# A change to a kernel

A Trainium2 kernel in raw Bass. Each change is traced through the code before it is run; then its result is given, and at the end why.

## The inputs

From the reference program:

~~~python
D_MODEL = 1024
BATCH = 1
SEQ = 1024
DEPTH = 1
DEC_BATCH = 8
DEC_SEQ = 4
PAST_LEN = 8192
PAGE_SIZE = 128
MIX_WIDTH = D_MODEL
POOL_WIDTH = MIX_WIDTH // 2
CONV_WIDTH = MIX_WIDTH - POOL_WIDTH
POOL_WINDOWS = (2, 4, 8, 16)
N_POOL_GROUPS = len(POOL_WINDOWS)
POOL_GROUP = POOL_WIDTH // N_POOL_GROUPS
POOL_STATE = max(POOL_WINDOWS) - 1
CONV_KERNEL = 31
CONV_STATE = CONV_KERNEL - 1
N_IN = POOL_WIDTH + 2 * CONV_WIDTH
PEER_HEADS = 8
PEER_KEY_DIM = 256
PEER_HALF = PEER_KEY_DIM // 2
N_KEYS = 128
N_EXPERTS = N_KEYS * N_KEYS
PEER_TOPK = 16
PEER_BLOCK = 128
N_MOD = 6
EPS = 1e-6
kernel_name = 'hybrid_pool_conformer_peer_adaln_step'
_drawn_inputs = setup_inputs
def setup_inputs(seed: int = 0) -> dict:
    key = jax.random.key(seed)
    ks = jax.random.split(key, 24)
    f32 = jnp.float32
    nrm = lambda k, shp, s: (jax.random.normal(k, shp, f32) * s).astype(f32)
    D = D_MODEL
    return {
        'x_prompt': nrm(ks[0], (BATCH, SEQ, D), 1.0),
        'x_sample': nrm(ks[1], (DEC_BATCH, DEC_SEQ, D), 1.0),
        'state_pool': nrm(ks[2], (DEPTH, DEC_BATCH, POOL_STATE, POOL_WIDTH), 1.0),
        'state_conv': nrm(ks[3], (DEPTH, DEC_BATCH, CONV_STATE, CONV_WIDTH), 0.5),
        'c_prompt': nrm(ks[4], (BATCH, D), 1.0),
        'c_sample': nrm(ks[5], (DEC_BATCH, D), 1.0),
        'w_ada': nrm(ks[6], (DEPTH, D, N_MOD * D), 0.5 * D ** -0.5),
        'b_ada': nrm(ks[7], (DEPTH, N_MOD * D), 0.02),
        'g_norm1': 1.0 + nrm(ks[8], (DEPTH, D), 0.05),
        'g_norm2': 1.0 + nrm(ks[9], (DEPTH, D), 0.05),
        'w_in': nrm(ks[10], (DEPTH, D, N_IN), D ** -0.5),
        'b_in': nrm(ks[11], (DEPTH, N_IN), 0.02),
        'w_pool': nrm(ks[12], (DEPTH, N_POOL_GROUPS, POOL_GROUP, POOL_GROUP), POOL_GROUP ** -0.5),
        'pool_scale': 1.0 + nrm(ks[13], (DEPTH, POOL_WIDTH), 0.1),
        'conv_w': nrm(ks[14], (DEPTH, CONV_KERNEL, 1, CONV_WIDTH), CONV_KERNEL ** -0.5),
        'conv_b': nrm(ks[15], (DEPTH, CONV_WIDTH), 0.02),
        'ln_g': 1.0 + nrm(ks[16], (DEPTH, CONV_WIDTH), 0.05),
        'ln_b': nrm(ks[17], (DEPTH, CONV_WIDTH), 0.02),
        'w_out': nrm(ks[18], (DEPTH, MIX_WIDTH, D), MIX_WIDTH ** -0.5),
        'b_out': nrm(ks[19], (DEPTH, D), 0.02),
        'w_query': nrm(ks[20], (DEPTH, D, PEER_HEADS * PEER_KEY_DIM), D ** -0.5),
        'sub_keys': nrm(ks[21], (DEPTH, PEER_HEADS, 2, N_KEYS, PEER_HALF), PEER_HALF ** -0.5),
        'u_table': nrm(ks[22], (DEPTH, N_EXPERTS, D), D ** -0.5),
        'v_table': nrm(ks[23], (DEPTH, N_EXPERTS, D), PEER_HEADS ** -0.5),
        'g_final': 1.0 + nrm(jax.random.fold_in(key, 99), (D,), 0.05),
    }
def setup_inputs(seed=0):
    import zlib
    import numpy as np
    out = dict(_drawn_inputs(seed))
    spreads = {}
    factors = {'g_norm2': 4.178,
     'b_in': 2.816,
     'pool_scale': 2.735,
     'conv_b': 8.0,
     'ln_g': 6.482,
     'ln_b': 21.447,
     'b_out': 6.887}
    for name, (base, spread) in spreads.items():
        noise = np.random.default_rng([zlib.crc32(name.encode()), seed]).standard_normal(out[name].shape)
        drawn = base * np.exp(spread * noise) if base else spread * noise
        out[name] = __import__('jax').numpy.asarray(drawn.astype(out[name].dtype))
    for name, factor in factors.items():
        out[name] = (out[name] * factor).astype(out[name].dtype)
    return out
~~~

## The kernel

This version passes the check below. Parts that the changes do not touch are left out, as marked.

~~~python
from contextlib import ExitStack
import concourse.bass as bass
from concourse import mybir
F32 = mybir.dt.float32
U32 = mybir.dt.uint32
ALU = mybir.AluOpType
ACT = mybir.ActivationFunctionType
AX = mybir.AxisListType.X
P = 128
D = 1024
KC = D // P
T = 1024
NB = T // P
NS = 8
TS = 4
S = NS * TS
NT = T + S
NR = 1 + NS
G = 4
WIN = [2, 4, 8, 16]
PS = 15
CK = 31
CS = CK - 1
GW = G * P
EPS = 1e-6
H = 8
K = 16
NKEY = 128
HALF = 512
CH = 4
NCH = P // CH
LAG = NCH // 2
V_LAG = LAG + 1
NSG = S // 4
PARTS = 4
PK = H * K // PARTS
PIECES = 6
HK2 = H * K // 2
NU = 6
NV = 5
RING = 3
LAST = NB - 1
SB = NB
GROUPS = [[0, 1], [2, 3, 4], [5, 6, 7, SB]]
# ... lines 45 to 51 stand in the diff
NSLOT = (NPP + 1) * NCH
DENSE = [[2, 3]]
DENSE_OF = {b: (r, q) for r, bs in enumerate(DENSE) for q, b in enumerate(bs)}
NDB = 2
DT = NDB * P
NTILE = NKEY + NDB
W_LAG = 4
VD_LAG = 6
NROUND = NKEY + VD_LAG
UNIT = 4
NUNIT = DT // UNIT
STOK = 16
NSTAGE = DT // STOK
IC = 8
NCHUNK = NKEY // IC
NUD, NVD, NGE = 4, 6, 4
MAXP = 3 * P
MAXN = MAXP + S
W_IN, W_OUT, W_Q = (2, 1, 0), (0, 1), (0, 1, 2, 3)
HK = KC // 2
def group_tiles(g):
    out = [("in", g, m, h) for m in range(3) for h in range(2)]
    out += [("out", g, n, i, h) for n in range(len(PASSES[g])) for i in range(2) for h in range(2)]
    return out + [("q", g, q, h) for q in range(PARTS) for h in range(2)]
HEAD = [t for t in group_tiles(0) if t[0] == "in"]
TAIL = [t for t in group_tiles(0) if t[0] != "in"]
TILES = [("ada", n, h) for n in range(4) for h in range(2)] + HEAD + [("ada", n, h) for n in range(4, 10) for h in range(2)]
TILES += TAIL + [("ada", n, h) for n in (10, 11) for h in range(2)]
FIRST = len(TILES)
PLACE = [0, 1, 2, 3, 4, 5, 6, 7] + [8, 10, 0, 1, 2, 3] + [6, 9, 8, 10, 0, 1, 2, 3, 6, 9, 8, 10]
PLACE += [0, 1, 2, 3] + [10, 8, 0, 1, 2, 3, 10, 0] + [1, 2, 3, 10]
for g_ in range(1, NG):
    TILES += group_tiles(g_)
TILE_NO = {t: i for i, t in enumerate(TILES)}
PLACE += [i % 2 for i in range(len(TILES) - FIRST)]
NTH = [sum(1 for j in range(i) if PLACE[j] == PLACE[i]) for i in range(len(TILES))]
BEFORE = [max([j for j in range(i) if PLACE[j] == PLACE[i]], default=None) for i in range(len(TILES))]
OUT_NO = {t: i for i, t in enumerate(t for t in TILES if t[0] == "out")}
Q_NO = {t: i for i, t in enumerate(t for t in TILES if t[0] == "q")}
def rows(b):
    return P if b < NB else S
SCORES = [(0, 0), (1, 0), (2, 0), (0, 1), (1, 1), (2, 1), (3, 0), (3, 1)]
SCORES += [(part, b) for bs in GROUPS[1:] for part in range(PARTS) for b in bs]
SCORE_NO = {x: i for i, x in enumerate(SCORES)}
TOPS = [(part, b) for b in range(NB + 1) for part in range(PARTS)]
TOP_NO = {x: i for i, x in enumerate(TOPS)}
def query_steps(g):
    out = []
    for part in range(PARTS):
        bs = GROUPS[g]
        out += [("q", part, b, 0) for b in bs] + [("q", part, bs[0], 1)]
        for a, b in zip(bs, bs[1:]):
            out += [("q", part, b, 1), ("s", part, a)]
        out.append(("s", part, bs[-1]))
    return out
def first_piece(b):
    return 0 if b < 2 else 2
def top_steps(todo):
    out = []
    for i, x in enumerate(todo):
        was = todo[i - 1:i]
        out += [("top", *x, j) for j in range(first_piece(x[1]), 1)] + [("exp", *w) for w in was]
        out += [("top", *x, j) for j in range(max(1, first_piece(x[1])), 3)] + [("nrm", *w) for w in was]
        half = [(w[1], w[0] // 2) for w in was if w[0] % 2 and w != (1, SB) and w[1] in POS_OF]
        out += [("turn", *h) for h in half] + [("turned", *h) for h in half] + [("top", *x, i) for i in (3, 4, 5)]
    b = todo[-1][1]
    if b in DENSE_OF:
        return out + [("gap", 1), ("exp", *todo[-1]), ("gap", 1), ("nrm", *todo[-1])]
    return out + [("gap", 1), ("exp", *todo[-1]), ("turn", b, 1), ("turned", b, 1), ("gap", 1), ("nrm", *todo[-1])]
def mixer_steps(g):
    bs = GROUPS[g]
    out = [("state",), ("gap", 1)] if SB in bs else []
    for i, b in enumerate(bs):
        out += ([("gap", 1)] if i >= 2 else []) + [("xn", b)] + ([("gap", 1)] if i == 1 else []) + [("x", a) for a in bs[i - 1:i]]
    out += [("gap", 1), ("x", bs[-1])]
    out += [("gap", 1)] if SB in bs else []
    out += [("in", g, m, h, c) for m in range(3) for h in range(2) for c in range(G)] + [("box", g)]
    out += [("conv", g, c, i) for c in range(G) for i in range(4)]
    out += [("pool", g, c) for c in range(G)]
    out += [("mean", g), ("gap", 1), ("centre", g), ("square", g), ("gap", 1), ("var", g), ("silu", g), ("gap", 1)]
    for n, bl in enumerate(PASSES[g]):
        out += [("out", b, n, i, h) for i in range(2) for h in range(2) for b in bl]
        out += [("gap", 1)] + [("add", b) for b in bl if b != SB]
        out += [("gap", 2), ("add", SB)] if SB in bl else []
        out += [("gap", 1)] + [("norm", b) for b in bl if b != SB]
        out += [("gap", 1)] + [("turn2", b) for b in bl if b != SB]
        if SB in bl:
            out += [("gap", 2), ("norm", SB), ("gap", 1), ("turn2", SB)]
    return out
COST = {"state": 3, "x": 1.5, "mean": 2.7, "var": 2.7, "out": 3.6, "turn2": 2, "q": 3.8, "s": 1.2, "state_out": 2}
COST_BLOCK = {"in": 0.88, "conv": 1.77, "pool": 0.45}
def lay_out():
    slots = [[] for _ in range(NSLOT)]
    load = [0] * len(slots)
    scored = {}
    def cost(i):
        if i[0] in COST_BLOCK:
            return COST_BLOCK[i[0]] * sum(rows(b) for b in GROUPS[i[1]]) / P
        return COST.get(i[0], 0) / (2 if i[0] == "q" and i[2] == SB else 1)
    def fill(items, at, room):
        last = at
        for i in items:
            if i[0] == "gap":
# ... lines 155 to 161 stand in the diff
                at += 1
            slots[at].append(i)
# ... lines 164 to 172 stand in the diff
        at, last = float(s0), s0
        for i in items:
            if i[0] == "gap":
                at = max(at, last + i[1])
                continue
            if i[0] == "top" and i[3] == first_piece(i[2]) and i[1:3] in scored:
                at = max(at, scored[i[1:3]] + 1)
            last = int(at)
            if i[0] == "turn" and (last - V_LAG) % LAG > LAG - 6:
                last = at = last + LAG - (last - V_LAG) % LAG
            slots[last].append(i)
            if i[0] == "top":
                step, left = max(s1 - at, 1) / n, PIECES - 1 - i[3]
                if i[1] == 0 and left and i[2] in POS_OF:
                    step = min(step, max(NCH * POS_OF[i[2]] - 4 - at, 0) / left) if i[2] else step
                at += step
                n -= 1
        return last
    at = 5
    for g in range(1, NG):
        steps = mixer_steps(g) + [("gap", 1)] + query_steps(g)
        if SB in GROUPS[g]:
            steps += [("state_out", s) for s in range(4)]
        at = fill(steps, at, ROOM[g])
    spread(top_steps([(part, 0) for part in range(1, PARTS)]), 0, 18)
    slots[5] += [("exp", 0, 0), ("nrm", 0, 0)]
    last = 0
# ... lines 200 to 207 stand in the diff
    at = max(s for s, todo in enumerate(steps) if any(x[0] not in pieces for x in todo)) + 2
    ends = []
    for r, bs in enumerate(DENSE):
        at = max(at, max(s for s, todo in enumerate(steps) if ("nrm", PARTS - 1, bs[-1]) in todo) + 2)
        slots[at] += [("numbers", r, q) for q in range(NDB)]
        for u in range(NUNIT):
            slots[at + u // GEN_UNITS[r]].append(("unit", r, u))
# ... lines 215 to 222 stand in the diff
    slots = [[] for _ in range(NSLOT)]
    taken = {NCH * (p + 1) + V_LAG: ("row", p) for p in range(NPP)}
    for r, at in enumerate(ends):
        for q in range(NDB):
            while any(abs(at - s) < 3 for s in taken):
                at += 1
            taken[at] = ("dense", r, q)
    for s in sorted(taken):
        slots[s].append(taken[s])
    order = [taken[s] for s in sorted(taken)] + [("row", NPP)]
    return slots, order
def build(nc, x_prompt, x_sample, state_pool, state_conv, c_prompt, c_sample, w_ada, b_ada, g_norm1, g_norm2,
          w_in, b_in, w_pool, pool_scale, conv_w, conv_b, ln_g, ln_b, w_out, b_out, w_query, sub_keys,
          u_table, v_table, g_final, y_prompt, y_sample, pool_prompt, conv_prompt, pool_sample, conv_sample):
    x1_dram = nc.dram_tensor("x1_scratch", [NT, D], F32, kind="Internal").ap()
    h2_dram = nc.dram_tensor("h2_scratch", [NB + 1, P, D], F32, kind="Internal").ap()
    mod_dram = nc.dram_tensor("mod_scratch", [12, P, P], F32, kind="Internal").ap()
    g_dram = [nc.dram_tensor(f"gates_scratch{r}", [NDB, NCHUNK, P, P // STOK, IC, STOK], F32, kind="Internal").ap() for r in range(len(DENSE))]
    with ExitStack() as ctx:
        def sb(name, shape, dt=F32):
            return ctx.enter_context(nc.sbuf_tensor(name, shape, dt))
        def sem(name):
            return ctx.enter_context(nc.semaphore(name))
        ps = [ctx.enter_context(nc.psum_tensor(f"bank{i}", [P, HALF], F32)) for i in range(8)]
        acc = ps[0:2]
        PAIR = ((2, 3), (4, 5))
        PROJ = (4, 5, 2, 3)
        ident = sb("ident", [P, P])
        mean_w = sb("mean_w", [P, P])
        ones1 = sb("ones1", [1, P])
        eps_c = sb("eps_c", [P, 1])
        sel = sb("sel", [P, S])
        iota = sb("iota", [P, K])
        inv = sb("inv", [P, G, 16])
        par = sb("par", [P, 36])
        bi, cb, lg, lb, psc, g1t = (par[:, a:z] for a, z in ((0, 12), (12, 16), (16, 20), (20, 24), (24, 28), (28, 36)))
        cw = sb("cw", [P, CK, G])
        modt = sb("modt", [P, 2, KC, NR])
        keyt = sb("keyt", [P, 2 * H, NKEY])
        wpn = sb("wpn", [P, G, P])
        wpw = sb("wpw", [P, G, P])
        gt1 = sb("gt1", [P, D])
        mod2 = sb("mod2", [P, 4, D])
        S2, A2, GT2 = range(3)
        gfin = mod2[:, 3]
        wring = sb("wring", [P, 2, HK, HALF])
        hbuf = sb("hbuf", [P, KC * MAXN])
        h1t = hbuf[:, :].rearrange("p (k n) -> p k n", k=KC)
        sq, rs = h1t[:, 0:G], h1t[:, G]
        bout = hbuf[0:1, KC * MAXN - D:KC * MAXN]
        mixt = sb("mixt", [P, 2 * G, MAXN])
        h2t = [hbuf[:, i * D:(i + 1) * D].rearrange("p (k t) -> p k t", k=KC) for i in range(3)]
        h2t.append(hbuf[:, 3 * D:3 * D + KC * S].rearrange("p (k t) -> p k t", k=KC))
        st_out = hbuf[0:S, 0:4 * GW].rearrange("p (s n) -> p s n", s=4)
        new_rows = hbuf[:, 4 * GW:4 * GW + 2 * G * S].rearrange("p (a g t) -> p a g t", a=2, g=G)
        BX = PS - 1
        box_a = mixt[:, 0:G, 0:BX + MAXP]
        box_b = hbuf[:, 0:3 * (BX + MAXP)].rearrange("p (g n) -> p g n", g=3)
        BS0, BS1 = 3 * (BX + MAXP), 3 * (BX + MAXP) + G * NS * (BX + TS)
        box_as = hbuf[:, BS0:BS1].rearrange("p (g b n) -> p g b n", g=G, b=NS)
        box_bs = hbuf[:, BS1:BS1 + 3 * NS * (BX + TS)].rearrange("p (g b n) -> p g b n", g=3, b=NS)
        zc = sb("zc", [P, G, CS + MAXP])
        zp = sb("zp", [P, G, PS + MAXP])
        zcs = sb("zcs", [P, G, NS, CS + TS])
        zps = sb("zps", [P, G, NS, PS + TS])
        dring = sb("dring", [P, 8, P])
        xr = sb("xr", [P, 2, D])
        sst = sb("sst", [P, 2, 4])
        nst = sb("nst", [P, 2, 4])
        u_ring = sb("u_ring", [P, NU, D])
        v_ring = sb("v_ring", [P, NV + 1, D])
        h2 = sb("h2", [P, 2, D])
        y = sb("y", [P, D])
        scratch = sb("scratch", [P, D])
        st = sb("st", [P, 6])
        qt = sb("qt", [P, 2, 4, P])
        s_mem = sb("s_mem", [P, 4, 4, NKEY])
        tops = sb("tops", [P, PARTS, 2, 4 * K])
        work = sb("work", [P, 2 * K * K])
        comb, comb_rep, s_rep = work[:, 0:K * K], work[:, K * K:2 * K * K], work[:, K * K:K * K + NKEY]
# ... lines 303 to 420 left out
        END_BLOCK = [POS[x[1]] if x[0] == "row" else DENSE[x[1]][x[2]] for x in END_ORDER]
        SPREAD_AT = (0, 1)
        def dots_before(s):
            return sum(1 for todo in dense[:s] for x in todo if x[0] == "round" and 0 <= x[2] - NDB - 1 < NKEY)
        def turns_before(s):
            return sum(1 for todo in steps[:s] for x in todo if x[0] == "turn")
        turned = [sum(1 for s_ in range(V_LAG + LAG * i) for step in steps[s_] if step[0] == "turn") for i in range(2 * NPP)]
        turned.append(2 * NPP + 1)
        def halves(s):
            return min(max((s - V_LAG) // LAG + 1, 0), 2 * NPP) + (s >= NPP * NCH + NSG + 2)
        def v_chunk(s):
            return divmod(s - V_LAG, NCH) if 0 <= s - V_LAG < NPP * NCH else None
# ... lines 433 to 442 left out
        TOP_MEM = {2: 4, 3: 0, 4: 1, 5: 2, 6: 3, 7: 4, SB: 0}
        def best(part, b):
# ... lines 445 to 447 left out
            m = tops[:, part] if q == 4 else s_mem[:, q].rearrange("p a m -> p (a m)").rearrange("p (r v k) -> p r v k", r=PARTS, v=2)[:, part]
# ... lines 449 to 454 left out
        def h2_cols(b):
            return h2t[3] if b == SB else h2t[GROUPS[GROUP_OF[b]].index(b)]
# ... lines 457 to 460 left out
        def prompt_cols(g):
            return P * sum(1 for b in GROUPS[g] if b < NB)
# ... lines 463 to 477 left out
        for bs in GROUPS:
            XUSE += ([("state", 0), ("state", 1)] if SB in bs else []) + [("x", b) for b in bs] + [("x1", b) for b in bs]
        XNO = {use: i for i, use in enumerate(XUSE)}
        transfers = [[] for _ in range(NSLOT)]
        for s_, todo in enumerate(steps):
            for step in todo:
# ... lines 484 to 486 left out
                elif kind == "x":
                    transfers[s_].append(("xr", XNO["x", step[1]] + 2))
                elif kind == "in" and step[2:] == (2, 1, G - 1):
                    transfers[s_].append(("bout", step[1]))
                elif kind == "add":
                    transfers[s_ + 1].append(("x1", step[1]))
                    if step[1] == LAST:
                        transfers[s_ + 1].append(("gt1",))
                elif kind == "norm":
                    transfers[s_ + 2].append(("h2", step[1]))
                    if step[1] == LAST:
                        transfers[s_ + 2].append(("mod2",))
                elif kind == "turn2" and step[1] < LAST:
                    transfers[s_ + 1].append(("xr", XNO["x1", step[1]] + 2))
                elif kind == "state_out":
                    transfers[s_ + 1].append(("state", step[1]))
        transfers[12].append(("mod",))
# ... lines 504 to 534 left out
        def _(sp):
# ... lines 536 to 539 left out
            def xr_load(i):
# ... lines 541 to 559 left out
                else:
                    src = x_prompt[0, b * P:(b + 1) * P, :] if b < NB else x_sample.rearrange("b t d -> (b t) d")
# ... lines 562 to 575 left out
            def h2_load(p):
                b = POS[p]
# ... lines 578 to 597 left out
            def ud_load(r, t):
# ... lines 599 to 601 left out
                else:
                    sp.wait_ge(h2_ps, NB + 1)
                    sp.wait_ge(x1_ready, NB + 1)
                    sp.wait_ge(s_ps, len(SCORES))
                    for i in range(2):
                        sp.wait_ge(x1_stored[i], 16 * (NB // 2 + 1 - i))
                        sp.wait_ge(h2_stored[i], 16 * (NB // 2 - i))
                if t < NDB:
                    b = DENSE[r][t]
# ... lines 611 to 615 left out
            def vd_load(r, i):
# ... lines 617 to 622 left out
                if n == 0:
                    sp.wait_ge(s_used, PARTS * (NB - 1))
# ... lines 625 to 637 left out
            def dense_transfers(*step):
# ... lines 639 to 648 left out
                elif kind == "round":
# ... lines 650 to 659 left out
            def sample_gt1():
                sp.wait_ge(x1_ready, NB)
                for r in range(NS):
                    mod_row(sp, gt1[r * TS:(r + 1) * TS, :], 2, 1 + r, TS, gt1s_in)
            def sample_mod2():
                sp.wait_ge(h2_ready, NB)
# ... lines 666 to 725 left out
            for s, todo in enumerate(transfers):
                for t in todo:
# ... lines 728 to 743 left out
                p = s // NCH
                for step in dense[s]:
                    dense_transfers(*step)
                if s % NCH == NCH - 2 and 0 < p < NPP:
                    h2_load(p + 1)
                for end in ends[s - 1] if s else []:
                    f = END_NO[end]
                    y_store(f)
                    if f < NB - 1:
                        y_load(f + 1)
            sp.wait_ge(x1_stored[SB % 2], 16 * (SB // 2 + 1))
# ... lines 755 to 758 left out
            sp.wait_ge(y_ready, NB + 1)
            for j in range(TS):
                sp.dma_start(y_sample[:, j, :], y[j * S:j * S + NS, :]).then_inc(y_stored, 16)
            sp.wait_ge(y_stored, NB * 16 + TS * 16)
            sp.wait_ge(st_stored, 16 * (4 + 2 * NS))
        @block.gpsimd
        def _(pool):
# ... lines 766 to 816 left out
            def u_fetch(b, k):
                n = b * P + k
                if k % PK == 0:
                    if b < NPP:
                        pool.wait_ge(found, TOP_NO[k // PK, POS[b]] + 1)
# ... lines 822 to 849 left out
            for p in range(NPP + 1):
                for c in range(NCH):
# ... lines 852 to 854 left out
                    if v_chunk(p * NCH + c):
                        b, vc = v_chunk(p * NCH + c)
                        for j in range(CH):
                            v_fetch(b, vc * CH + j)
# ... lines 859 to 865 left out
        def _(act):
            act.wait_ge(c_in, 32)
            act.activation(csil, csil, ACT.Silu).then_inc(csil_ready, 1)
            def diagonals(g, c, q):
                if g == NG - 1 and c == 0 and q == 0:
                    act.wait_ge(s_used, PARTS * len(GROUPS[1]))
# ... lines 872 to 881 left out
            def x_columns(b):
                act.wait_ge(xt_ps, b + 1)
                t0, n = cols(b)
                for k in range(KC):
                    if b < NB:
                        last = act.activation(h1t[:, k, t0:t0 + n], ps[pair(b)[k // 4]][:, k % 4 * P:(k % 4 + 1) * P], ACT.Identity,
                                              bias=modt[:, 0, k, 0:1], scale=modt[:, 1, k, 0:1])
                if b == SB:
# ... lines 890 to 936 left out
            def h2_columns(b):
                act.wait_ge(h2_ps, b + 1)
                for h in range(2 if b < NB else 0):
                    last = act.activation(h2_cols(b)[:, 4 * h:4 * h + 4, :], ps[pair(b)[h]][:, :].rearrange("p (a t) -> p a t", a=4), ACT.Copy)
                if b == SB:
# ... lines 942 to 949 left out
            def take_scores(part, b):
                act.wait_ge(s_ps, SCORE_NO[part, b] + 1)
                if SCORE_NO[part, b] >= 2 * PARTS + 2:
                    act.wait_ge(s_used, SCORE_NO[part, b] - 2 * PARTS - 1)
# ... lines 954 to 990 left out
            def gates_taken(r, q):
# ... lines 992 to 995 left out
                else:
                    act.wait_ge(mix_ps, NB + 1)
# ... lines 998 to 1015 left out
            def unit_out(r, u):
# ... lines 1017 to 1019 left out
                if n == 0:
                    act.wait_ge(h2_ready, NB + 1)
# ... lines 1022 to 1046 left out
            def dense_step(*step):
                if step[0] == "numbers":
                    gates_taken(*step[1:])
                elif step[0] == "unit":
                    second_keys(*step[1:])
                elif step[0] == "last":
                    unit_out(step[1], NUNIT - 1)
                else:
                    dense_round(*step[1:])
# ... lines 1056 to 1102 left out
            for part, b in SCORES[:2 * PARTS]:
# ... lines 1104 to 1108 left out
            for p in range(NPP + 1):
                for c in range(NCH):
                    if v_chunk(p * NCH + c):
                        b, vc = v_chunk(p * NCH + c)
                        h, i = divmod(vc, LAG)
# ... lines 1114 to 1120 left out
                    for end in ends[p * NCH + c]:
                        fin_root(END_NO[end])
                    for step in dense[p * NCH + c]:
                        dense_step(*step)
# ... lines 1125 to 1128 left out
                    for step in steps[p * NCH + c]:
# ... lines 1130 to 1174 left out
            fin_root(NB)
        @block.vector
        def _(dve):
# ... lines 1178 to 1206 left out
            def sample_columns():
                t0, n = cols(SB)
                dve.wait_ge(xt_taken, SB + 1)
# ... lines 1210 to 1222 left out
            def glu(g, c):
# ... lines 1224 to 1228 left out
                if SB in GROUPS[g]:
# ... lines 1230 to 1234 left out
            def boxes(g):
                dve.wait_ge(hp_ready, g * G + G)
                todo = [(box_a, box_b, zp, BX + prompt_cols(g))]
                if SB in GROUPS[g]:
                    todo.append((box_as, box_bs, zps, BX + TS))
                for a, b, z, n in todo:
# ... lines 1241 to 1276 left out
            def add_x(b):
# ... lines 1278 to 1280 left out
                if b < NB:
# ... lines 1282 to 1292 left out
            def norm(b):
                n = rows(b)
                x, h = xr_at("x1", b)[0:n], norm_tile(b)
                if b < NB:
# ... lines 1297 to 1319 left out
            def key_top(part, b, i):
                vals, idx = best(part, b)
# ... lines 1322 to 1328 left out
            def pair_top(part, b, j):
                vals = best(part, b)[0]
# ... lines 1331 to 1343 left out
            def piece(part, b, i):
# ... lines 1345 to 1352 left out
                elif i == 2:
                    if b < 2:
                        key_top(part, b, 3)
                    if (part, b) == (PARTS - 1, 0):
                        dve.drain().then_inc(s0_used, 1)
                    dve.tensor_copy(sif[:, :, :], best(part, b)[1])
# ... lines 1359 to 1365 left out
                elif i == 4:
                    if part == 0 and DENSE_OF.get(b, (0, 0))[0]:
# ... lines 1368 to 1382 left out
            def normalise(part, b):
# ... lines 1384 to 1390 left out
                if b in DENSE_OF and part == PARTS - 1:
# ... lines 1392 to 1394 left out
            def transposed_numbers(b, h):
                p = POS_OF[b]
                if b < NB:
# ... lines 1398 to 1411 left out
            def dots(b, c, j0, j1):
                if c == 0 and j0 == 0:
                    if b >= 2:
                        dve.wait_ge(h2_in, 16 * (b - 1 if b < NPP else NPP - 2 + P // S))
                for j in range(j0, j1):
# ... lines 1417 to 1444 left out
            def dense_step(*step):
                if step == ("numbers", 0, 0):
                    for a in range(P // K):
                        dve.tensor_scalar(iota_e[:, a * K:(a + 1) * K], iota[:, :], float(a * K), None, ALU.add)
                    dve.memset(one_c, 1.0)
                    dve.drain().then_inc(const_e_ready, 1)
                elif step[0] == "unit":
                    first_keys(*step[1:])
                elif step[0] == "round":
                    dense_weights(*step[1:])
            def weigh(b, h):
                if b < NPP:
                    dve.wait_ge(gel_ready, PARTS * b + 2 * h + 2)
# ... lines 1458 to 1462 left out
                else:
                    dve.wait_ge(gel_ready, PARTS * NPP + 1)
# ... lines 1465 to 1475 left out
            def finish(end):
                f = END_NO[end]
                dve.wait_ge(gfin_in, 16)
                dve.wait_ge(gt2_in, 16 if f < NB else 16 * (1 + TS))
# ... lines 1480 to 1492 left out
                dve.wait_ge(y_in, 16 * (f + 1 if f < NB else NB + TS))
# ... lines 1494 to 1534 left out
            for p in range(NPP + 1):
                for c in range(NCH):
                    todo = dense[p * NCH + c]
                    for end in ends[p * NCH + c]:
                        finish(end)
                    for j in range(CH):
                        if p < NPP or c < NSG:
                            dots(p, c, j, j + 1)
                        for step in todo[j * len(todo) // CH:(j + 1) * len(todo) // CH]:
                            dense_step(*step)
                    dve.drain()
                    for step in steps[p * NCH + c]:
# ... lines 1547 to 1554 left out
                        elif kind == "x" and step[1] == SB:
# ... lines 1556 to 1568 left out
                        elif kind == "best":
# ... lines 1570 to 1586 left out
                    if p == NPP - 1 and c == NCH - 1:
# ... lines 1588 to 1592 left out
        def _(pe):
# ... lines 1594 to 1618 left out
            def x_turned(b):
                pe.wait_ge(xn_ready, b + 1)
                n = rows(b)
                if SB in GROUPS[GROUP_OF[b]]:
# ... lines 1623 to 1625 left out
                for k in range(KC):
                    out = ps[pair(b)[k // 4]][:, k % 4 * P:(k % 4 + 1) * P] if b < NB else ps[pair(b)[0]][:, k * S:(k + 1) * S]
                    last = pe.transpose(out, xr_at("x", b)[0:n, k * P:(k + 1) * P], ident[0:n, 0:n])
                last.then_inc(xt_ps, 1)
            def project(g, m, h, c):
# ... lines 1631 to 1634 left out
                elif m == 0 and c == 0:
                    pe.wait_ge(xt_taken, GROUPS[g][-1] + 1)
                    if SB in GROUPS[g]:
# ... lines 1638 to 1646 left out
            def convolve(g, c, q0, q1):
                np = prompt_cols(g)
                if q0 == 0:
# ... lines 1650 to 1652 left out
                    if SB in GROUPS[g]:
# ... lines 1654 to 1656 left out
                for q in range(q0, q1):
                    pe.wait_ge(diag_ready, batch_no(g, c, q) + 1)
                    for j in range(4 * q, min(4 * q + 4, CK)):
                        last = pe.matmul(ps[2 + c % 2][:, 0:np], diag_at(g, c, j), zc[:, c, j:j + np], start=(j == 0), stop=(j == CK - 1))
                        if SB in GROUPS[g]:
# ... lines 1662 to 1664 left out
            def pool_out(g, c):
# ... lines 1666 to 1669 left out
                if SB in GROUPS[g]:
# ... lines 1671 to 1677 left out
                if SB in GROUPS[g]:
# ... lines 1679 to 1717 left out
            def h2_turned(b):
                pe.wait_ge(h2_ready, b + 1)
                for k in range(KC):
                    if b < NB:
# ... lines 1722 to 1740 left out
            def scores(part, b):
# ... lines 1742 to 1747 left out
                for a in range(4):
                    if b < NB:
# ... lines 1750 to 1755 left out
            def numbers(b, h, s):
                p = POS_OF[b]
                pe.wait_ge(found, TOP_NO[2 * h + 1, b] + 1)
                if b + h:
                    pe.wait_ge(eidt_ready, 2 * p + h if b < NB else 2 * p)
# ... lines 1761 to 1764 left out
                if b < NB:
# ... lines 1766 to 1792 left out
                i = 2 * b + h
                pe.wait_ge(act_ready, i + 1)
                if dots_before(s):
                    pe.wait_ge(ge_ready, dots_before(s))
                pe.wait_ge(eidt_ready, turned[i])
                if i:
                    pe.wait_ge(act_taken, i)
                if b < NPP:
                    for a in range(2):
                        last = pe.matmul(ps[6][a * HK2:(a + 1) * HK2, P:2 * P], act_w[:, h * HK2:(h + 1) * HK2], ident[:, :], start=True, stop=True)
                    last.then_inc(act_ps, 1)
                else:
                    pe.matmul(ps[6][:, P:P + S], act_w[:, :], sel[:, :], start=True, stop=True).then_inc(act_ps, 1)
            def gates_turned(r, q):
                n = NDB * r + q
                pe.wait_ge(numbers_ready, n + 1)
                if n == 0:
                    pe.wait_ge(s_taken, len(SCORES))
                    pe.wait_ge(qt_ready, len(SCORES))
                    pe.wait_ge(st_ready, 4)
                elif q == 0:
                    pe.wait_ge(ut_ready, 2 * NTILE * r)
                    pe.wait_ge(dacc_free, NDB * r)
                else:
                    pe.wait_ge(gates_ready, n)
                for x in range(3):
                    last = pe.transpose(ps[7][:, x * P:(x + 1) * P], dn[:, q, x], ident[:, :])
                last.then_inc(gates_ps, 1)
            def unit(r, u):
                n = r * NUNIT + u
                pe.wait_ge(oh_i_ready, n + 1)
                pe.wait_ge(oh_j_ready, n + 1)
                if n >= 4:
                    pe.wait_ge(unit_taken, n - 3)
                for i in range(UNIT):
                    last = pe.matmul(ps[2 + n % 4][:, i * P:(i + 1) * P], oh_j[:, n % 2, i], oh_i[:, n % 2, i], start=True, stop=True)
                last.then_inc(unit_ps, 1)
            def tile_turned(n, h):
                if h == 0:
                    pe.wait_ge(ud_in[n % NUD], 16 * (n // NUD + 1))
                if n + h:
                    pe.wait_ge(ut_ready, 2 * n + h)
                for a in range(4):
                    last = pe.transpose(ps[7][:, a * P:(a + 1) * P], ud[n % NUD][:, (4 * h + a) * P:(4 * h + a + 1) * P], ident[:, :])
                last.then_inc(ut_ps, 1)
            def dense_values(r, i, q):
                n = r * NKEY + i
                if q == 0:
                    pe.wait_ge(vd_in[n % NVD], 16 * (n // NVD + 1))
                    pe.wait_ge(wd_ready, n + 1)
                    if n == 0:
                        pe.wait_ge(unit_taken, NUNIT)
                    elif i == 0:
                        pe.wait_ge(unit_taken, NUNIT * (r + 1))
                for h in range(2):
                    last = pe.matmul(ps[2 + 2 * q + h][:, :], ge[:, n % NGE, q * P:(q + 1) * P], vd[n % NVD][:, h * HALF:(h + 1) * HALF],
                                     start=(i == 0), stop=(i == NKEY - 1))
                last.then_inc(vd_ps, 1)
            def dense_dots(r, i, s):
                n = r * NKEY + i
                pe.wait_ge(act_taken, halves(s))
                pe.wait_ge(eidt_ready, turns_before(s))
                pe.wait_ge(ut_ready, 2 * (r * NTILE + NDB + i + 1))
                if n:
                    pe.wait_ge(ge_ready, n)
                for k in range(KC):
                    last = pe.matmul(ps[6][:, DT:2 * DT], ut[i % 2][:, k * P:(k + 1) * P], ht[:, k, :], start=(k == 0), stop=(k == KC - 1))
                last.then_inc(a_ps, 1)
            def dense_round(r, m, s):
                for h in range(2):
                    if m < NTILE:
                        tile_turned(r * NTILE + m, h)
                    if 0 <= m - VD_LAG < NKEY:
                        dense_values(r, m - VD_LAG, h)
                if 0 <= m - NDB - 1 < NKEY:
                    dense_dots(r, m - NDB - 1, s)
            def dense_step(s, *step):
                if step[0] == "numbers":
                    gates_turned(*step[1:])
                elif step[0] == "unit":
# ... lines 1873 to 1887 stand in the diff
                        pe.wait_ge(landed, 16 * (times + 1))
                    for h in range(2):
                        for j in (j0, j0 + 1):
                            n = b * P + 4 * c + j
                            last = pe.matmul(acc[h][j * S:(j + 1) * S, :], act_x[:, i % 2, j, a:a + S],
                                             v_place(n)[0][:, h * HALF:(h + 1) * HALF], start=(c == 0), stop=(c == n_rows - 1))
                            if h:
                                last.then_inc(v_free, 1)
            pe.wait_ge(const_ready, 1)
            pe.wait_ge(csil_ready, 1)
            for k in range(KC):
                last = pe.transpose(ps[7][:, k * NR:(k + 1) * NR], csil[:, k * P:(k + 1) * P], ident[0:NR, 0:NR])
            last.then_inc(ct_ps, 1)
            pe.wait_ge(ct_ready, 1)
            modulation(0)
            pe.wait_ge(par_in, 16 * 7)
            pe.transpose(ps[6][:, 0:36], prow, ident[0:36, 0:36])
            pe.transpose(ps[6][:, P:P + CK * G], cwrow, ident[0:CK * G, 0:CK * G]).then_inc(par_ps, 1)
            modulation(1)
            modulation(2)
            pe.wait_ge(par_ready, 1)
            modulation_turned(0)
            modulation_turned(1)
            for b in GROUPS[0]:
                x_turned(b)
            modulation(3)
            modulation_turned(2)
            modulation_turned(3)
            for m in range(3):
                for h in range(2):
                    for c in range(G):
                        project(0, m, h, c)
            modulation(4)
            modulation(5)
            for c in range(PE_CONV):
                convolve(0, c, 0, NQ)
            keys_turned(0)
            keys_turned(1)
            for n in range(6, 10):
                modulation(n)
            keys_turned(2)
            keys_turned(3)
            for c in range(G):
                pool_out(0, c)
            mean(0)
            variance(0)
            for b, i in ((0, 0), (0, 1), (1, 0)):
                for h in range(2):
                    mix(b, 0, i, h)
            for part, b in SCORES[:2 * PARTS]:
                if part == 0:
                    h2_turned(b)
                for h in range(2):
                    query(part, b, h)
                scores(part, b)
                if (part, b) == (0, 0):
                    for h in range(2):
                        mix(1, 0, 1, h)
            modulation(10)
            modulation(11)
            for p in range(NPP + 1):
                for c in range(NCH):
                    todo = dense[p * NCH + c]
                    if p == NPP and c == NSG + 2:
                        weights(NPP, 0, p * NCH + c)
                    if v_chunk(p * NCH + c):
# ... lines 1954 to 1964 stand in the diff
                        kind = step[0]
                        if kind == "state":
                            states_turned()
                        elif kind == "x":
                            x_turned(step[1])
                        elif kind == "in":
                            project(*step[1:])
                        elif kind == "conv":
                            convolve(step[1], step[2], 2 * step[3], 2 * step[3] + 2)
                        elif kind == "pool":
                            pool_out(*step[1:])
                        elif kind == "mean":
                            mean(step[1])
                        elif kind == "var":
                            variance(step[1])
                        elif kind == "out":
                            mix(*step[1:])
                        elif kind == "turn2":
                            h2_turned(step[1])
                        elif kind == "q":
                            query(*step[1:])
                        elif kind == "s":
                            scores(*step[1:])
                        elif kind == "turn":
                            numbers(*step[1:], p * NCH + c)
                        elif kind == "state_out":
                            states_out(step[1])
            for c in range(NSG):
                tokens(NPP, c)
_INS = ['x_prompt', 'x_sample', 'state_pool', 'state_conv', 'c_prompt', 'c_sample', 'w_ada', 'b_ada', 'g_norm1', 'g_norm2',
        'w_in', 'b_in', 'w_pool', 'pool_scale', 'conv_w', 'conv_b', 'ln_g', 'ln_b', 'w_out', 'b_out', 'w_query', 'sub_keys',
        'u_table', 'v_table', 'g_final']
_OUTS = [(1, T, D), (NS, TS, D), (1, 1, PS, GW), (1, 1, CS, GW), (1, NS, PS, GW), (1, NS, CS, GW)]
def kernel(**inputs):
    import numpy as _np
    import concourse.bacc as _bacc
    from concourse import mybir as _mybir
    from concourse.bass_utils import run_bass_kernel_spmd as _run
    nc = _bacc.Bacc("TRN2", target_bir_lowering=False, num_devices=1)
    arrays, args = {}, []
    for name in _INS:
        a = _np.ascontiguousarray(inputs[name])
        arrays[f"in_{name}_dram"] = a
        args.append(nc.dram_tensor(f"in_{name}_dram", a.shape, _mybir.dt.from_np(a.dtype), kind="ExternalInput").ap())
    for i, shape in enumerate(_OUTS):
        args.append(nc.dram_tensor(f"out_{i}_dram", shape, _mybir.dt.float32, kind="ExternalOutput").ap())
    build(nc, *args)
    r = _run(nc, [arrays], core_ids=[0])
    return tuple(r.results[0][f"out_{i}_dram"] for i in range(len(_OUTS)))
~~~

## The check

Each version is built for the chip and then run in the instruction-level simulator with its race detector on. The run must end, and the outputs must be finite and agree with the reference within bounds. A version can fail by a data race, a semaphore race, a deadlock, NaN or inf, wrong values, a read of memory that it has not written, or a refusal by the build. The simulator fills memory that was never written with NaN and refuses most reads of bytes that still belong to an earlier tile.

## Change 1, to the kernel above

~~~diff
--- before.py
+++ after.py
@@ -45,7 +45,7 @@
 NG = len(GROUPS)
 GROUP_OF = {b: g for g, bs in enumerate(GROUPS) for b in bs}
 PASSES = [[bs[i:i + 2] for i in range(0, len(bs), 2)] for bs in GROUPS]
-ROOM = [None, 12, 13]
+ROOM = [None, 7, 8]
 POS = [0, 1, 4, 5, 6, 7, SB]
 NPP = len(POS) - 1
 POS_OF = {b: p for p, b in enumerate(POS)}
@@ -155,7 +155,7 @@
                 at = max(at, last + i[1])
                 continue
             if i[0] == "s":
-                at = max(at, scored.get("last", 0) + 1)
+                at = max(at, scored.get("last", 0) + 2)
             while load[at] >= (9 if at < LAG else room):
                 if LAG <= at < NCH:
                     load[at + 1] += load[at] - room
@@ -164,9 +164,9 @@
             load[at] += cost(i)
             last = at
             if i[0] == "s":
-                scored["last"], scored[i[1:]] = at, at
+                scored["last"], scored[i[1:]] = at, at + 1
                 for h in range(2):
-                    slots[at].append(("best", *i[1:], h))
+                    slots[at + h].append(("best", *i[1:], h))
         return at
     def spread(items, s0, s1):
         n = sum(1 for i in items if i[0] == "top")
@@ -200,8 +200,8 @@
     for b, (s0, s1) in TOP_SLOTS.items():
         last = spread(top_steps([(part, b) for part in range(PARTS)]), max(last, s0), s1)
     return slots
-TOP_SLOTS = {1: (20, 30), 2: (36, 47), 3: (47, 57), 4: (55, 72), 5: (80, 96), 6: (98, 122), 7: (122, 152), SB: (152, NSLOT - NCH - 4)}
-GEN_UNITS, ROUNDS = (6,), (2,)
+TOP_SLOTS = {1: (20, 30), 2: (44, 54), 3: (52, 70), 4: (58, 84), 5: (104, 122), 6: (118, 136), 7: (136, 160), SB: (160, NSLOT - NCH - 6)}
+GEN_UNITS, ROUNDS = (6,), (2.2,)
 def lay_out_dense(steps):
     slots = [[] for _ in range(NSLOT)]
     pieces = {"exp", "nrm", "top", "turn", "turned"}
@@ -215,8 +215,8 @@
         at += (NUNIT - 1) // GEN_UNITS[r] + 1
         slots[at].append(("last", r))
         for m in range(NROUND):
-            slots[at + m // ROUNDS[r]].append(("round", r, m))
-        at += (NROUND - 1) // ROUNDS[r] + 1
+            slots[at + int(m / ROUNDS[r])].append(("round", r, m))
+        at += int((NROUND - 1) / ROUNDS[r]) + 1
         ends.append(at)
     return slots, ends
 def lay_out_ends(ends):
@@ -1873,15 +1873,15 @@
                     unit(*step[1:])
                 elif step[0] == "round":
                     dense_round(*step[1:], s)
-            def tokens(b, c, pairs=(0, 2)):
+            def tokens(b, c):
                 i, r = c // 8, c % 8
-                if r == 0 and 0 in pairs:
+                if r == 0:
                     pe.wait_ge(x_ready, 4 * b + i + 1)
-                if c == 0 and b and 0 in pairs:
+                if c == 0 and b:
                     pe.wait_ge(acc_free, b)
                 n_rows = NCH if b < NPP else NSG
                 a = XB + 31 * r - 8 * (i % 2)
-                for j0 in pairs:
+                for j0 in (0, 2):
                     for j in (j0, j0 + 1):
                         n = b * P + 4 * c + j
                         _, landed, times = v_place(n)
@@ -1954,11 +1954,7 @@
                         b, vc = v_chunk(p * NCH + c)
                         if vc % LAG == 0:
                             weights(b, vc // LAG, p * NCH + c)
-                        tokens(b, vc, (0,))
-                        for step in todo[:len(todo) // 2]:
-                            dense_step(p * NCH + c, *step)
-                        tokens(b, vc, (2,))
-                        todo = todo[len(todo) // 2:]
+                        tokens(b, vc)
                     for step in todo:
                         dense_step(p * NCH + c, *step)
                     for step in steps[p * NCH + c]:
~~~

### Trace

1. The diff, hunk by hunk.
- `ROOM` goes from 12, 13 to 7, 8: the load per slot in `fill` for groups 1 and 2 from slot 16 on, so most mixer and query steps move.
- Successive `"s"` steps are 2 slots apart instead of 1.
- `scored[part, b]` becomes `at + 1`, and `("best", part, b, 1)` moves one slot after its scores (VectorE, `s_mem`, `s_used`).
- `TOP_SLOTS` windows open later for blocks 2 to SB; `ROUNDS` goes from 2 to 2.2.
- Dense rounds are placed at `int(m / 2.2)`; `ends` follows.
- `tokens` loses `pairs`; the waits on `x_ready` and `acc_free` stay.
- TensorE runs a whole `tokens(b, vc)` before the slot's dense steps.

2. Constants: `NCH` 32, `LAG` 16, `V_LAG` 17, `NPP` 6, `NSLOT` 224, `NROUND` 134, `NUNIT` 64. No shape, bank or operand changes.

3. `fill` for group 1 (blocks 2, 3, 4), from slot 5. Costs per step: in 2.64, conv 5.31, pool 1.35. Below slot 16 the limit is 9; slots 16 to 31 carry their excess over 7 forward.
- x steps: slots 6, 7, 8.
- 24 in steps: 3 in slot 8, 4 each in 9 to 13, the last in 14.
- 16 conv steps: two each in 14, 15, 16, then 17, 18, 19, 20, two in 21, 22, 23, 24, 25, 26 (load 7.10).
- pool and mean in the slot after the last conv, var two slots on. Pass 0 outs: two a slot, then add, norm and turn2, one slot apart.
- Block 4 outs start in the slot of that turn2; block 4's own turn2 comes five slots after it.
- Queries from 43: s(0,2) 45, s(0,3) 47, s(0,4) 49; part 1 at 52, 54, 56; part 2 at 59, 61, 63; part 3 at 66, 68, 70.

4. Group 2 (5, 6, 7, SB), room 8, from slot 70. Costs: in 2.86, conv 5.75, pool 1.46.
- state 70, x steps 72 to 75, in steps three a slot in 76 to 83, conv two a slot in 84 to 91.
- pool 92, var 94, pass 0 outs 95 to 97, turn2 100; pass 1 outs from 100, then turn2(7) and turn2(SB).
- Scores in the order 5, 6, 7, SB: part 0 at 112, 114, 116, 118; part 1 at 121, 123, 125, 127; part 2 at 130, 132, 134, 136; part 3 at 139, 141, 143, 145. state_out ends in 146.

5. Does VectorE meet a `best` before its reader? `spread` holds the first piece to `at = max(at, scored[i[1:3]] + 1)`, now score slot + 2, one after `best` half 1. Closed by that line. `take_scores` waits `s_used >= SCORE_NO - 9`: number 10 (slot 49) needs 1, and the `best` of number 8 lies in 45 and 46. The wait trails by two scores, four slots, so it is met. The states at slot 70 and `diagonals` waiting `s_used >= 12` come at slot 84, after `best(3,4,1)` in 71. The waits inside the `best` branch and the writers of `s_mem` are left out.

6. `spread` against the consumers. Block at position p is fetched by `u_fetch` and read by `dots(p, c, ...)` from slot 32p, part k from about 32p + 8k, behind `found >= TOP_NO + 1`. `TOPS` counts in block order, so block 4 needs blocks 2 and 3 done first.
- Block 2: parts start at 47, 54, 61, 68, each the score slot + 2. With `s1` = 54 passed, the step is `1 / n`; four pieces per part, n from 16. The last part runs 68, 68.25, 68.58, 69.08, then exp 70, nrm 71.
- Block 3 starts at `max(71, 52)` = 71. All `scored + 1` values (49 to 70) are past. The steps 1/16 + ... + 1/2 sum to 2.38, so the last top is in 73, exp 74, nrm 75.
- Block 4 starts at 75. For part 0, `max(64 - 4 - 75, 0) / left` is 0, so its pieces 2 to 5 all land in slot 75.

7. Is slot 75 early enough for position 2? On VectorE each slot runs `if p < NPP or c < NSG: dots(p, c, j, j + 1)` before its steps. `dots(2, 0, 0, 1)` stands in slot 64. It reads the rows gathered by `u_fetch(2, 0)`, which begins with `pool.wait_ge(found, TOP_NO[k // PK, POS[b]] + 1)`, here `TOP_NO[0, 4] + 1` = 17. TensorE's `numbers` waits on `found` for the top of the same block, and the top pieces are in VectorE's `piece`; the increment line itself is left out. The seventeenth top is issued by VectorE in slot 75, eleven slots after the dots that need it. The Trainium skill, "PSUM — Partial Sum Buffer", states that the VectorE queue is strict FIFO.

8. The turns give a second, printed, route. `("turn", 4, 0)` comes after the pieces of part 2 begin, near slot 78 or later; `(78 - 17) % 16` = 13 exceeds 10, so it is pushed to 81. The gather needs the transposed numbers only if the left-out lines say so, but `weights(2, 0)` runs at slot 64 + 17 = 81 with `pe.wait_ge(act_ready, 5)`, ahead of that slot's steps, and `act_ready` rests on dots of block 4, which rest on the gather.

9. How does the cycle close? The wait of `dots` on the landed `u_ring` row is left out. Since dots in slot 64 need expert rows chosen in slot 75 by the same engine, a wait there blocks VectorE for ever: GpSimd waits for `found` 17, VectorE waits for the row, and `found` comes from VectorE later. The layout's own guard, `NCH * POS_OF - 4`, shows part 0 is meant to finish four slots before the position begins; here it is 15 slots past that mark. Is the estimate sensitive to a slip? Even ignoring nrm gaps, block 2 part 3 cannot start before s(3,2) + 2 = 68, and blocks 3 and 4 follow it through `last`. An error of five slots or more in step 3 would be needed, and 24 full q steps of 3.8 at two per slot with the spacing of 2 bound it from below near the same value.

10. Later blocks. Block 5 sits at position 3, slot 96, yet its window opens at 104 and s(0,5) is in slot 112, so its first top is at 114. The window alone, 104 > 96, repeats the cycle with no arithmetic needed. In the passing code the window was 80 to 96. Block 6 (128) waits for block 5 part 3 at 141, also late.

11. Could the build stop first? Dense work starts near 148, units take 11 slots, last at 159, rounds span `int(133 / 2.2)` = 60 slots, end 220. `lay_out_ends` has rows taken at 49 + 32p up to 209, and places the dense ends at 220 and 223, the last valid index. A start later by one slot would index past the list. The start is the last non-piece step + 2: state_out at 145 (load: s 1.2, plus q SB none), four steps of cost 2 from 145 give loads 3.2, 5.2, 7.2, 9.2, so all lie in 145, correcting step 4. The start is 147, the end 219, dense ends 219 and 222; one slot of margin remains. SB's spread ends near 186 to 190, inside the list.

12. The `tokens` merge keeps each wait and the matmul order within `acc`; it only moves dense steps later on TensorE, and adds no fault visible in print.

13. Weighing. The certain fault is the cycle between VectorE's dots and its own later tops, at slot 64 and, independent of the slot count, at slot 96. An index error in the layout is possible only on a miscount of two slots. An earlier race from the moved steps cannot be shown. The forecast is a deadlock.

Verdict before the run: it deadlocks (chance of passing: 6 in 100).

### Result

The version deadlocked.

~~~text
DeadlockException: Deadlock detected!
simulate(): machine quiescent with 13 timeline(s) still parked — deadlock:
  Core 0: PL waits for DVE, DVE waits for PL.
  Core 0: PL is stuck at I-2914 (EventSemaphore, just before kernel.py:827): found (Sem209) is 12 and must be >= 17. DVE I-12828 (Drain, just before kernel.py:1420) would add 1, but comes 131 instructions after I-12690, where DVE is stuck; 23 more instructions would add to it.
  Core 0: DVE is stuck at I-12690 (CustomDveAnt, kernel.py:1420): u_in4 (Sem133) is 672 and must be >= 688. PL I-2917 (DMACopy, kernel.py:827) would add 16, but comes 2 instructions after I-2914, where PL is stuck; 95 more instructions would add to it.
  Core 0: PE is stuck at I-19412 (EventSemaphore, just
~~~

## Trying a fix

Steps 7 and 9. PL needs `found` 17, block 4's first top, but has 12; DVE waits for `u_in4` 688 = 16 * 43, row 256, first of `dots(2, 0, ...)`. Step 10's late block 5 needs mending too: scores and windows must precede slots 64 and 96.

~~~diff
--- before.py
+++ after.py
@@ -46,5 +46,5 @@
 GROUP_OF = {b: g for g, bs in enumerate(GROUPS) for b in bs}
 PASSES = [[bs[i:i + 2] for i in range(0, len(bs), 2)] for bs in GROUPS]
-ROOM = [None, 7, 8]
+ROOM = [None, 12, 13]
 POS = [0, 1, 4, 5, 6, 7, SB]
 NPP = len(POS) - 1
@@ -156,5 +156,5 @@
                 continue
             if i[0] == "s":
-                at = max(at, scored.get("last", 0) + 2)
+                at = max(at, scored.get("last", 0) + (1 if i[2] < GROUPS[2][0] else 2))
             while load[at] >= (9 if at < LAG else room):
                 if LAG <= at < NCH:
@@ -201,5 +201,5 @@
         last = spread(top_steps([(part, b) for part in range(PARTS)]), max(last, s0), s1)
     return slots
-TOP_SLOTS = {1: (20, 30), 2: (44, 54), 3: (52, 70), 4: (58, 84), 5: (104, 122), 6: (118, 136), 7: (136, 160), SB: (160, NSLOT - NCH - 6)}
+TOP_SLOTS = {1: (20, 30), 2: (36, 47), 3: (47, 57), 4: (55, 72), 5: (80, 96), 6: (118, 136), 7: (136, 160), SB: (160, NSLOT - NCH - 6)}
 GEN_UNITS, ROUNDS = (6,), (2.2,)
 def lay_out_dense(steps):
~~~

Group 1 scores now end in slot 46, so block 4 starts at 58 and its part 0 ends at 60, before 64. Block 5 starts at 83, before 96, and its last part at 107, before 120. Blocks 6, 7 and SB keep the later windows and still lead. Dense ends fall near 186 and 189, inside 224. The split `best`, 2.2 rounds and whole `tokens` stay; left-out waits in the dense work are the main risk. Chance of passing: 73 in 100.

The patched version passed the check.

The run confirms that the patched version passes the check; it was not run on a chip. It proves no hunk alone, `ROOM` 13 for group 2 included. The patch cures the order but gives up the lower rooms, four of the seven moved windows (blocks 2 to 5) and group 1's two-slot spacing. "scores and windows must precede slots 64 and 96" is false: of the tops of blocks 4 and 5 only part 0's must, with every top that `TOPS` lists earlier, because `found` is a count in that order. The guard's `max(..., 0)` hides a missed mark and could refuse it.

## Why change 1 failed

The rule comes from the code: for a position `p` below `NPP`, part 0's top, and every top that `TOPS` lists before it, must precede slot `NCH * p` in VectorE's program. Part k's top must precede slot `NCH * p` + 8k, since a part is `PK` = 32 rows and a slot takes `CH` = 4. In the first kernel, rooms of 12 and 13, one-slot spacing and the windows (36, 47), (47, 57), (55, 72) and (80, 96) protected it. A chip would hang too (not run): the Trainium skill, "PSUM — Partial Sum Buffer", gives VectorE a strict FIFO queue.

The trace in hindsight. Step 7 decided it; the message confirms the left-out wait and increment that steps 7 and 9 assumed. False:
- Step 3: "17, 18, 19, 20, two in 21" lists 17 convs; the last is in 24. "s(0,2) 45" is 42; "66, 68, 70" is 60, 62, 64.
- Step 4: "112, 114, 116, 118" is 107, 109, 111, 113; the group starts at 64, not 70, and the parts are eight slots apart, so the last score is in 137, not 145.
- Step 5: "slot 49" is 46; the `best` of number 8 lies in 42 and 43, `best(3,4,1)` in 65, and group 2's convs start in 78.
- Steps 6, 7: "Block 4 starts at 75" is 71, so "eleven slots" is seven. Block 2's parts start at 44, 50, 56, 62, and block 3 starts at 65, inside its window, with a step of 5/16.
- Step 8: "78" is 77; the push to 81 stands.
- Step 9: "s(3,2) + 2 = 68" is 62, and "15 slots past that mark" is 11. The claimed lower bound is false: step 3 was six slots off, and the cycle still closes.
- Step 10: "first top is at 114" is 109; "part 3 at 141" is 133.
- Step 11: "219 and 222" is 212 and 215. The start is 140, not 147: the last non-piece step is `best` half 1 of the last score, in 138, one slot after state_out. The margin is eight slots, so step 13's "two slots" is false too.

To carry over. When a change moves steps in a slot schedule, find for each consumer the slot of the increment that its wait chain needs, and check that an engine which both produces and consumes issues the producer first. Windows chained by `max(last, s0)` carry one block's delay into the next block whenever `last` passes its `s0`.
